# A change to a kernel

A Trainium2 kernel in Tile. Each change is traced through the code before it is run; then its result is given, and at the end why.

## The inputs

From the reference program:

~~~python
D_MODEL = 1024
BATCH = 1
SEQ = 1024
DEPTH = 1
CHUNK = 64
N_META = 16
EPS = 1e-6
POOL_GROUPS = 4
POOL_WINDOWS = (2, 4, 8, 16)
POOL_WIDTH = D_MODEL // 4
POOL_GDIM = POOL_WIDTH // POOL_GROUPS
CONV_WIDTH = D_MODEL // 4
CONV_KSIZE = 31
FOX_HEADS = 8
FOX_HEAD_DIM = 64
FOX_WIDTH = FOX_HEADS * FOX_HEAD_DIM
Q_BLOCK = 128
N_BRANCH = 3
IN_SPLITS = (POOL_WIDTH, CONV_WIDTH, CONV_WIDTH, FOX_WIDTH, FOX_WIDTH, FOX_WIDTH, FOX_HEADS, N_BRANCH * D_MODEL)
N_IN = sum(IN_SPLITS)
N_GROUPS = 4
EXPERTS_PER_GROUP = 4
N_EXPERTS = N_GROUPS * EXPERTS_PER_GROUP
TOP_K = 2
EXPERT_HIDDEN = D_MODEL // 4
MAX_STREAM_OFFSET = 4096
D_RNN = D_MODEL
LRU_BLOCK_W = 256
LRU_BLOCKS = D_RNN // LRU_BLOCK_W
CONV_W = 4
LRU_C = 8.0
MLA_HEADS = 16
V_HEAD = D_MODEL // MLA_HEADS
QK_NOPE = 64
QK_ROPE = 32
QK_HEAD = QK_NOPE + QK_ROPE
Q_LORA = 768
KV_LORA = 256
ROPE_THETA = 10000.0
N_BRANCH_2 = 2
IN_SPLITS_2 = (D_RNN, D_RNN, Q_LORA, KV_LORA, QK_ROPE, N_BRANCH_2 * D_MODEL)
def setup_inputs(seed=0):
    out = dict(first_inputs(seed))
    for name, value in second_inputs(seed + 1).items():
        if name != "x":
            out[name + "_2"] = value
    return out
def setup_inputs(seed=0):
    import zlib
    import numpy as np
    out = dict(_drawn_inputs(seed))
    spreads = {}
    factors = {'router_g_b': 3.791,
     'router_e_b': 6.258,
     'lru_ba_2': 54.642,
     'lru_bx_2': 33.655,
     'q_a_g_2': 4.033,
     'kv_a_g_2': 3.708,
     'q_norm_g_2': 4.871,
     'k_norm_g_2': 4.809,
     'router_group_b_2': 17.303,
     'router_expert_b_2': 13.926}
    for name, (base, spread) in spreads.items():
        noise = np.random.default_rng([zlib.crc32(name.encode()), seed]).standard_normal(out[name].shape)
        drawn = base * np.exp(spread * noise) if base else spread * noise
        out[name] = __import__('jax').numpy.asarray(drawn.astype(out[name].dtype))
    for name, factor in factors.items():
        out[name] = (out[name] * factor).astype(out[name].dtype)
    return out
~~~

## The kernel

This version passes the check below. Parts that the changes do not touch are left out, as marked.

~~~python
from contextlib import ExitStack
import numpy as np
import concourse.bass as bass
import concourse.tile as tile
from concourse import mybir
from concourse._compat import with_exitstack
F32 = mybir.dt.float32
F32R = mybir.dt.float32r
BF = mybir.dt.bfloat16
I32 = mybir.dt.int32
AF = mybir.ActivationFunctionType
OP = mybir.AluOpType
# ... lines 13 to 15 left out
T = 1024
D = 1024
NM = 16
# ... lines 19 to 32 left out
class Side:
# ... lines 34 to 36 left out
    def add(self, tag, gen, after=-1):
        self.q.append((tag, gen, after))
    def step(self):
        tag, gen, _ = self.q[0]
        try:
            v = next(gen)
# ... lines 43 to 61 left out
class Lay:
# ... lines 63 to 71 left out
    def most(self):
        best = 0
        for last in range(self.NP - 1, self.E):
            low = self.caps[last] + 1 if last >= self.NP else 0
            f = {0: 0}
            for p in range(last + 1):
                c, g = self.caps[p], {}
                least = low if p >= self.NP else 0
                for blocks in range(0, 9):
                    rows = max(least, c + 1 + 128 * (blocks - 1)) if blocks else least
                    if rows > T or (blocks == 0 and rows > c):
                        continue
                    for b, n in f.items():
                        k = b + blocks
                        if n + rows <= 2 * T and n + rows < g.get(k, 1 << 30):
                            g[k] = n + rows
# ... lines 88 to 90 left out
class Kern:
    def __init__(self, ctx, tc, A, out, dbg=None):
        self.ctx, self.tc, self.A, self.out, self.dbg_out = ctx, tc, A, out, dbg or {}
# ... lines 94 to 97 left out
        self.slab = ent(tc.tile_pool(name="slab", bufs=1))
# ... lines 99 to 103 left out
        self.LD, self.LS = 3, 1
# ... lines 105 to 107 left out
        return self.slab.tile([128, SLOT], dt, name="s4", tag="s4", bufs=42)
    def h(self, dt=F32):
        return self.slab.tile([128, 512], dt, name="s2", tag="s2", bufs=8)
# ... lines 111 to 116 left out
        return self.slab.tile([128, n], dt, name=f"{tag}{n}", tag=f"{tag}{n}", bufs=bufs)
# ... lines 118 to 143 left out
    def w_ahead(self):
        while self.wdma < min(len(self.wq), self.wi + self.LD + 1):
            self.w_emit(self.wdma)
            self.wdma += 1
        while self.wspl < min(self.wdma, self.wi + self.LS + 1):
# ... lines 149 to 161 left out
        ve, gp, A = self.ve, self.gp, self.A
# ... lines 163 to 214 left out
    def rstd_a(self, ss, n, width, rows=128):
        v, q = self.s(width)[:rows], self.s(width)[:rows]
# ... lines 217 to 228 left out
    def rstd(self, ss, n, width, rows=128):
        return self.rstd_b(*self.rstd_a(ss, n, width, rows))
# ... lines 231 to 266 left out
    def attn_max(self, H, half):
        qA, kA, KM, off = H["qA"], H["kA"], H["KM"], H["sh"]
        b1, b2 = (off + 384, off + 896) if off else (512, 1024)
        mx = self.MX[half][H["n"] % 2]
        for ii in range(4):
            i = 4 * half + ii
            end = off + 128 * (i + 1)
            ch = [(0, min(b1, end), 0)]
            if end > b1:
                ch.append((b1, min(b2, end), min(b1, end - 256)))
            if end > b2:
                ch.append((b2, end, end - 256))
            for j, (c0, c1, s0) in enumerate(ch):
                n = max(c1 - s0, 256)
                ps = self.p()
                last = j == len(ch) - 1
# ... lines 283 to 307 left out
    def attn_stream(self, units, side, lag=2):
        pend, later = [], []
        def pv(it):
            H, U, half, j, rows, c, pf, first, last = it
# ... lines 312 to 314 left out
            self.mm(o[:66, c:], H["v"](j)[:rows], pf[:rows, c:], first, last and not c)
# ... lines 316 to 323 left out
        for u, (tag, geth, half) in enumerate(units):
            side.unit = u
            side.ensure(tag)
            H = geth()
# ... lines 328 to 330 left out
            U = {}
            for n, j in enumerate(order):
                diag = j >= 4 * half
                start = 128 * j - sh - q0
                rows = min(128, q0 + 512 + sh - 128 * j)
# ... lines 336 to 339 left out
                ksl = slice(128 * j, 128 * j + rows)
                qsl = slice(q0 + c, q0 + 512)
                for i, (k, q, K) in enumerate(H["P"]):
                    self.mm(s[:rows, c:], k[:K, ksl], q[:K, qsl], i == 0,
                            i == len(H["P"]) - 1 and not (diag and H["mT"] is not None))
                if diag and H["mT"] is not None:
                    e = min(start + 128, 512)
                    self.mm(s[:rows, c:e], self.idb[:rows, :rows], H["mT"][:rows, 128 + c - start:128 + e - start],
# ... lines 348 to 350 left out
                self.ac.activation(pf[:rows, c:], s[:rows, c:], AF.Exp)
                if diag and H["mT"] is None:
                    self.ac.activation(pf[64:128, start:start + 64], self.zb[64:128, 0:1].to_broadcast([64, 64]), AF.Copy)
                pend.append((H, U, half, j, rows, c, pf, n == 0, n == len(order) - 1))
# ... lines 355 to 368 left out
    def pair_stream(self, units, side, lag):
        pend, later, blk = [], [], 0
        def pv(it):
            Hs, U, half, j, rows, c, pf, first, last = it
# ... lines 373 to 375 left out
            for hh, H in enumerate(Hs):
                self.te.matmul(o[64 * hh:64 * hh + 64, c:], H["v"](j)[:rows], pf[:rows, hh, c:],
# ... lines 378 to 386 left out
        for u, (tag, geth, half) in enumerate(units):
# ... lines 388 to 390 left out
            H = Hs[0]
# ... lines 392 to 395 left out
            for n, j in enumerate(order):
                diag = j >= 4 * half
                start = 128 * j - sh - q0
                rows = min(128, q0 + 512 + sh - 128 * j)
                c = max(0, start)
                ext = 256 - (512 - c) if 64 < 512 - c < 256 else 0
                ksl = slice(128 * j, 128 * j + rows)
                qsl = slice(q0 + c - ext, q0 + 512)
                pf = self.t()[:, :1024].rearrange("p (h q) -> p h q", h=2)
                for hh, H in enumerate(Hs):
                    s = self.p()
                    for i, (k, q, K) in enumerate(H["P"]):
                        self.mm(s[:rows, c - ext:], k[:K, ksl], q[:K, qsl], i == 0,
                                i == len(H["P"]) - 1 and not (diag and H["mT"] is not None))
                    if diag and H["mT"] is not None:
                        e, z = min(start + 128, 512), c - ext
                        self.mm(s[:rows, z:e], self.idb[:rows, :rows], H["mT"][:rows, 128 + z - start:128 + e - start],
                                False, True)
                    self.ac.activation(pf[:rows, hh, c:], s[:rows, c:], AF.Exp)
# ... lines 415 to 422 left out
                elif n == 1:
                    U["acc"] = acc = self.t()[:, :1024].rearrange("p (h q) -> p h q", h=2)
                    eng.tensor_copy(acc[:, :, :c], prev[:, :, :c])
                    eng.tensor_tensor(acc[:rows, :, c:], prev[:rows, :, c:], pf[:rows, :, c:], op=OP.add)
                    prev = None
                else:
                    eng.tensor_tensor(acc[:rows, :, c:], acc[:rows, :, c:], pf[:rows, :, c:], op=OP.add)
                pend.append((Hs, U, half, j, rows, c, pf, n == 0, n == len(order) - 1))
# ... lines 431 to 465 left out
        A = self.A
# ... lines 467 to 501 left out
    def u_one(self):
        A, te, ac, ve = self.A, self.te, self.ac, self.ve
# ... lines 504 to 516 left out
        self.LD, self.LS = 1, -1
# ... lines 518 to 520 left out
        self.LD = 3
# ... lines 522 to 540 left out
        self.LS = 0
        self.w_ahead()
        for k in range(8):
# ... lines 544 to 546 left out
            if k in (3, 5, 7):
                self.LS += 1
                self.w_ahead()
        P = None
        self.LS = 1
# ... lines 552 to 556 left out
        def rest():
            ss = self.s(4)
            for i in range(4):
                self.sumsq(xs[4 + i][:, :D], ss[:, i:i + 1])
                if i % 2:
                    yield
            r = self.rstd(ss, D, 4)
            for i in range(4):
                ve.tensor_scalar(xs[4 + i][:, :D], xs[4 + i][:, :D], r[:, i:i + 1], None, op0=OP.mult)
                if i % 2:
                    yield
            ps = self.p()
            for k in range(8):
                te.transpose(ps[:, k * NM:(k + 1) * NM], mt[:NM, k * 128:(k + 1) * 128], self.idn[:NM, :NM])
            for k in range(8):
                pk = ps[:, k * NM:(k + 1) * NM]
                ac.activation(self.uh[k][:, 0:NM], pk, AF.Copy, scale=g[:, k:k + 1])
                ve.scalar_tensor_tensor(self.ul[k][:, 0:NM], pk, g[:, k:k + 1], self.uh[k][:, 0:NM],
                                        op0=OP.mult, op1=OP.subtract)
            yield
            for k in range(8):
                ps = self.p()
                for i in range(4):
                    te.transpose(ps[:, i * 128:(i + 1) * 128], xs[4 + i][:, k * 128:(k + 1) * 128], self.idn)
                evac(k, ps, 1)
                if k % 4 == 3:
                    yield
        z = rest()
        for _ in v:
            next(z, None)
    def v_one(self):
        A, ve, ac = self.A, self.ve, self.ac
# ... lines 589 to 595 left out
        for grp, bs in ((0, (1, 2, 3)), (1, (1, 2, 3)), (0, (0,)), (1, (0,)), (0, (4, 5, 6, 7, 8)), (1, (4, 5, 6, 7, 8))):
            nc_, a = (264, 8) if grp == 0 else (256, 0)
            for b in bs:
                rows = 128 if b < 8 else NM
                cs = slice(b * 128, b * 128 + rows)
                p0 = self.p()
                for k in range(8):
# ... lines 603 to 605 left out
                    for u, w in ((uh, wh), (uh, wl), (ul, wh)):
                        f, e = k == 0 and u is uh and w is wh, k == 7 and u is ul
                        self.mm(p0[:rows, :nc_], u, w[:, o:o + nc_], f, e)
                o = (b % 2) * 528 + grp * 264
                hv = V[b // 2][:rows, o:o + 264].rearrange("p (h c) -> p h c", h=4)
                pv = p0[:rows, a:a + 256].rearrange("p (h c) -> p h c", h=4)
                ac.activation(hv[:, :, 0:64], pv, AF.Copy)
                self.gp.tensor_copy(hv[:, :, 64:66], self.one16[:rows, 0:4, :])
                if grp == 0:
                    ve.tensor_add(fg[:rows, b, :], p0[:rows, 0:8], bf[:rows, :])
# ... lines 616 to 619 left out
    def forget(self):
# ... lines 621 to 635 left out
        for b in range(9):
            rows = 128 if b < 8 else NM
            ps = self.p()
            self.te.transpose(ps[:8, :rows], lfv[:rows, b, :], self.idn[:rows, :rows])
            c0 = b * 128
            ac.activation(fr[:8, c0:c0 + rows], ps[:8, :rows], AF.Copy, scale=-1.0)
        F = self.t()
        on = self.t()
# ... lines 644 to 703 left out
    def prep_one(self, KQ, SE, h, half, Hs):
# ... lines 705 to 707 left out
        if half == 0:
            qA, qB, kA, kB = SE[h % 2]
            H = Hs[h] = dict(n=h, qA=qA, qS=qB, kA=kA, kS=kB, KM=66, KF=67, sh=NM, ad=AD1, mQ=self.mQ1, mT=self.mT1,
# ... lines 711 to 716 left out
        H = Hs[h]
# ... lines 718 to 731 left out
    def make_ys(self):
        self.ys = {}
        z = self.t()
        self.ve.memset(z, 0.0)
        for lay in self.lays:
            ys = self.ys[lay.E] = self.d([lay.RB + lay.MS * 128, D], F32, f"ys{lay.E}")
            for b in range(lay.MS):
                if b % 3 == 0:
                    yield
                self.sy.dma_start(ys[lay.RB + b * 128:lay.RB + (b + 1) * 128, :], z[:, :D])
    def attn_one(self):
# ... lines 743 to 761 left out
        for pr in range(4):
            if pr == 2:
                self.LD, self.LS = 1, 1
# ... lines 765 to 773 left out
            if pr == 0:
                fgt = self.forget()
                next(fgt)
            KQ[pr] = self.kq_one()
            next(fgt, None)
# ... lines 779 to 783 left out
    def attn_units(self, heads, prep, Hs, done):
# ... lines 785 to 791 left out
        for n, h in enumerate(heads):
            def geth(h=h, end=n == len(heads) - 1):
                H = Hs[h]
                if end:
                    self.LD, self.LS = 3, 1
# ... lines 797 to 809 left out
    def pair_units(self, pairs, prep, Hs, done):
# ... lines 811 to 816 left out
        def ready(n, hs):
            late = []
            def go(x):
                v = next(x[1], None)
# ... lines 821 to 824 left out
                late.append([PUT, *x[1:]])
                return max(v, 0)
            for half in range(2):
                for g, tag in [(prep(h, half), None) for h in hs] + [
                        (mx(h, half), (n, half) if h % 2 else None) for h in hs]:
                    for v in g:
                        if v < 0:
                            late.append([PUT, g, tag])
                            break
                        yield v
                        for x in late:
                            x[0] -= 1
                        if late and late[0][0] <= 0:
                            v = go(late.pop(0))
                            if v:
                                yield v
            while late:
                yield -1
                go(late.pop(0))
        units = []
        for n in range(pairs):
            hs = (2 * n, 2 * n + 1)
            def geth(hs=hs, n=n):
                if n == pairs - 1:
                    self.LD, self.LS = 3, 1
# ... lines 850 to 859 left out
        A, ac, ve = self.A, self.ac, self.ve
# ... lines 861 to 893 left out
        A, ac, ve, cw = self.A, self.ac, self.ve, self.cw
# ... lines 895 to 942 left out
    def pool_one(self):
        A, ac, ve = self.A, self.ac, self.ve
# ... lines 945 to 947 left out
        L = NM + T
        for c in range(2):
# ... lines 950 to 956 left out
            for w in (2, 4, 8, 16)[:2 + 2 * c]:
                self.gp.tensor_tensor(oth[:, lo + step:L], cur[:, lo + step:L], cur[:, lo:L - step], op=OP.add)
# ... lines 959 to 961 left out
                for g in range(2):
                    if (2, 4, 8, 16)[2 * c + g] == w:
                        gs = slice(g * 64, g * 64 + 64)
                        ve.scalar_tensor_tensor(df[gs, :T], oth[gs, NM:L], 1.0 / w, a[gs, NM:L],
# ... lines 966 to 982 left out
    def merge_one(self):
# ... lines 984 to 991 left out
        def branch(W, o, ys, nk, g, first, m):
            pa, pb = self.ytile(W, o, ys, nk)
# ... lines 994 to 1009 left out
        for m in range(8):
            next(zero, None)
            next(zero, None)
# ... lines 1013 to 1033 left out
    def ytile(self, W, o, ys, nk):
        wh, wl = W
        pa, pb = self.p(), self.p()
        for k in range(nk):
            ks = slice(o + k * 128, o + k * 128 + 128)
            for w, j in ((wh, 0), (wh, 1), (wl, 0)):
                f, e = k == 0 and w is wh and j == 0, k == nk - 1 and w is wl
                self.mm(pa, w[:, ks], ys[k][j][:, 0:512], f, e)
                self.mm(pb, w[:, ks], ys[k][j][:, 512:1024], f, e)
# ... lines 1043 to 1045 left out
    def mix_load(self, wr_g, wr_e, br_g, br_e, g_ffn, E):
        R = 4 + E
# ... lines 1048 to 1060 left out
    def mix_ahead(self, ks):
        self.st = []
        self.mix_st(0, ks)
        self.LD, self.LS = 3, 1
        self.w_ahead()
    def mix_out(self, resid, g_ffn, lay, tag, kept=None):
        ac, ve, te = self.ac, self.ve, self.te
        E = lay.E
        R = 4 + E
        rw, rb, gc = self.mw
        self.mw = None
        L = self.slab.tile([128, 8, 36], F32, name="L", tag="L", bufs=1)
        vs = self.d([T, D], F32, "vs" + tag)
# ... lines 1074 to 1079 left out
        def router(todo):
            vs = []
            for i, h, r in todo:
# ... lines 1083 to 1089 left out
                vs.append(vT)
            yield
            ps = self.p()
            n = len(vs) * 128
            for j, vT in enumerate(vs):
# ... lines 1095 to 1097 left out
            vs = vT = None
# ... lines 1099 to 1102 left out
            for j, (i, h, r) in enumerate(todo):
                te.transpose(ps[:, j * 64:j * 64 + R], lt[:R, j * 128:j * 128 + 128], self.idn[:R, :R])
                ve.scalar_tensor_tensor(L[:, i, :R], ps[:, j * 64:j * 64 + R], r, rb[:, :R], op0=OP.mult, op1=OP.add)
# ... lines 1106 to 1130 left out
            if k == 5:
                self.mix_st(0, [7])
            if k < 6:
                prep(k + 2)
            for i in range(G):
                step(k, i, P[i])
            if k in (0, 3) and tail:
                tail.pop(0)()
        tail, self.st = None, []
        self.mix_st(1, range(8))
        gb = self.t()
        self.bcast(g_ffn, D, gb)
        ve.tensor_tensor(rw[:, :, :R], rw[:, :, :R], gc[:, :, None].to_broadcast([128, 8, R]), op=OP.mult)
        rest = []
        def evac(i, p0, p1):
            h = self.hk[i]
            rs = slice(i * 128, i * 128 + 128)
            ve.tensor_add(h[:, 0:512], h[:, 0:512], p0)
            ve.tensor_add(h[:, 512:1024], h[:, 512:1024], p1)
            if kept is not None:
                self.gp.dma_start(kept[rs, :], h[:, :D])
                self.hk[i] = None
            v = self.t()
            if i == 7:
                self.gp.tensor_tensor(v[:, :D], h[:, :D], gb[:, :D], op=OP.mult)
                yield
            ss = self.s(1)
            self.sumsq(h[:, :D], ss)
            if i == 7:
                yield
            r = self.rstd(ss, D, 1)
            if i == 7:
                pend[0][2] = r
                yield
            if i == 7:
                v, hg = self.t(), v
                ac.activation(v[:, :D].rearrange("t (k p) -> t k p", k=8), hg[:, :D].rearrange("t (p k) -> t k p", k=8),
                              AF.Copy, scale=r)
            else:
                ve.scalar_tensor_tensor(v[:, :D].rearrange("t (k p) -> t k p", k=8),
                                        h[:, :D].rearrange("t (p k) -> t k p", k=8), r,
                                        gb[:, :D].rearrange("t (p k) -> t k p", k=8), op0=OP.mult, op1=OP.mult)
            self.gp.dma_start(vs[rs, :], v[:, :D])
            if i < 7:
                pend.append((i, h, r))
            yield
        row(G)
        next(evac(0, *P.pop(0)))
        for i in range(G, 8):
            n = (0, 2, 2, 2, 1)[i - G]
            todo, pend = router(pend[:n]) if n else None, pend[n:]
            if i < 7:
                row(i + 1)
            ps = self.p(), self.p()
            for k in range(8):
# ... lines 1186 to 1195 stand in the diff
                    part(k, nxt)
                if i == 4 and k == 3 or i == 3 and k == 7:
                    next(evac(i - 2, *P.pop(0)))
                if i == 7:
                    W[k] = mg[k] = None
            if i == 3:
                mg, self.st = nxt, None
                nxt = None
            todo = None
            if i == 4:
                R_ = self.route_new(lay)
            last = self.hk[i]
            ev = evac(i, *ps)
            next(ev)
            ps = None
            if i == 5:
                ch = self.choose(L, lay, 0, 4, R_)
                next(ch)
        pend.append([7, last, None])
# ... lines 1215 to 1231 stand in the diff
        return vs, self.route(L, lay, R_, tag)
    def choose(self, L, lay, t0, t1, R):
        ac, ve, te = self.ac, self.ve, self.te
        W = 192
        E, n = lay.E, t1 - t0
        EG = E // 4
        arena, at = self.t(), [0]
        def mk(*shape):
            w = n * int(np.prod(shape))
            t = arena[:, at[0]:at[0] + w]
            at[0] += w
            if len(shape) == 1:
                return t.rearrange("p (a b) -> p a b", b=shape[0])
            if len(shape) == 2:
                return t.rearrange("p (a b c) -> p a b c", b=shape[0], c=shape[1])
            return t
        def bc(x, m):
            return x[:, :, None].to_broadcast([128, n, m])
        def red(x, op, o=None):
            o = mk() if o is None else o
            ve.tensor_reduce(o, x, axis=AX.X, op=op)
            return o
        def first(x, m, k, oh):
            io = self.io[:, None, :k].to_broadcast([128, n, k])
            e = mk(k)
            ve.tensor_tensor(e, x, bc(m, k), op=OP.is_equal)
            ve.scalar_tensor_tensor(e, io, float(-k), e, op0=OP.add, op1=OP.mult)
            i = red(e, OP.min)
            ve.scalar_tensor_tensor(oh, io, float(-k), bc(i, k), op0=OP.add, op1=OP.is_equal)
            return oh
        ts = slice(t0, t1)
        gl = L[:, ts, 0:4]
        ohg = first(gl, red(gl, OP.max, R["gm"][:, ts]), 4, mk(4))
        es4 = mk(4, EG)
        ve.tensor_tensor(es4, L[:, ts, 4:4 + E].rearrange("p t (g j) -> p t g j", g=4),
                         ohg[:, :, :, None].to_broadcast([128, n, 4, EG]), op=OP.mult)
        es = red(es4.rearrange("p t g j -> p t j g"), OP.add, mk(EG))
        ohs = [first(es, red(es, OP.max, R["m1"][:, ts]), EG, mk(EG))]
        ve.scalar_tensor_tensor(es, ohs[0], NEG, es, op0=OP.mult, op1=OP.add)
        ohs.append(first(es, red(es, OP.max, R["m2"][:, ts]), EG, mk(EG)))
        for k in range(2):
            ve.tensor_tensor(R["A"][:, k, ts, :].rearrange("p t (g j) -> p t g j", g=4),
                             ohg[:, :, :, None].to_broadcast([128, n, 4, EG]),
                             ohs[k][:, :, None, :].to_broadcast([128, n, 4, EG]), op=OP.mult)
        ve.tensor_tensor(R["Ab"][:, ts, :], R["A"][:, 0, ts, :], R["A"][:, 1, ts, :], op=OP.add)
        for t in range(t0, t1):
            ve.tensor_tensor(R["S"][:, t + 1, :], R["S"][:, t, :], R["Ab"][:, t, :], op=OP.add)
        if t1 == 8:
            ve.tensor_copy(R["S"][:, 9, :], R["S"][:, 8, :])
        yield
        cum = self.p()
        te.matmul(cum[:, :n * E], self.onesb, R["S"][:, ts, :].rearrange("p t e -> p (t e)"), start=True, stop=False)
        te.matmul(cum[:, :n * E], self.upper, R["Ab"][:, ts, :].rearrange("p t e -> p (t e)"), start=False, stop=True)
        bt = self.slab.tile([128, 2 * SLOT], BF, name="s4", tag="s4", bufs=42)
        C2 = bt[:, :4 * n * E].rearrange("p (k t c e) -> p k t c e", k=2, t=n, c=2)
# ... lines 1287 to 1294 left out
            ve.tensor_tensor(C2[:, k, :, 1, :], R["A"][:, k, ts, :], bc(self.tid[:, ts], E), op=OP.mult)
# ... lines 1296 to 1302 left out
    def route_new(self, lay):
        E, sm, ve, gp = lay.E, self.slab, self.ve, self.gp
        R = {}
# ... lines 1306 to 1325 left out
        for src, dst in ((self.io[:, :E], R["kb"]), (pm, R["kc"])):
            gp.tensor_scalar(dst, src, float(-lay.NP), -131072.0, op0=OP.add, op1=OP.mult)
# ... lines 1328 to 1330 left out
        while p < E:
            q = p
            while q < E and lay.caps[q] == lay.caps[p]:
                q += 1
            gp.memset(R["cap"][:, p:q], float(lay.caps[p]))
            gp.tensor_scalar(R["base"][:, p:q], self.io[:, p:q], float(-p), float(lay.caps[p]),
                             op0=OP.add, op1=OP.mult)
            gp.tensor_scalar(R["base"][:, p:q], R["base"][:, p:q], float(lay.base[p]), None, op0=OP.add)
            p = q
        return R
    def route(self, L, lay, R, tag):
        ve, te = self.ve, self.te
        E, W, sm = lay.E, 192, self.slab
# ... lines 1344 to 1367 left out
        r = dict(lay=lay, idx=idx)
        R["ix"] = None
        r["gen"] = self.route_rest(L, lay, R, tag, r, tr, ar, bt)
        return r
    def route_rest(self, L, lay, R, tag, r, tr, ar, bt):
        ac, ve, te, gp = self.ac, self.ve, self.te, self.gp
        E, MS, RB = lay.E, lay.MS, lay.RB
# ... lines 1375 to 1408 left out
        at = self.t()
# ... lines 1410 to 1433 left out
        slot = sm.tile([128, 16], I32, name="slot", tag="slot", bufs=1)
# ... lines 1435 to 1450 left out
        R1 = self.slab.tile([128, 2 * SLOT], BF, name="s4", tag="s4", bufs=42)[:, :2048]
# ... lines 1452 to 1464 left out
        ve.scalar_tensor_tensor(ixf, ps[:, MS:2 * MS], 128.0, ixf, op0=OP.mult, op1=OP.add)
        lix = sm.tile([128, MS], I32, name="lix", tag="lix", bufs=1)
        ve.tensor_copy(lix, ixf)
        ps = None
        yield
        cw = sm.tile([128, 16], F32, name="cw", tag="cw", bufs=1)
        dg = mk(32).rearrange("p (t g) -> p t g", g=4)
        ve.tensor_tensor(dg, L[:, :, 0:4], R["gm"][:, :, None].to_broadcast([128, 8, 4]), op=OP.subtract)
        ac.activation(dg, dg, AF.Exp)
        pg, d, q = (mk(8) for j in range(3))
        ve.tensor_reduce(pg, dg, axis=AX.X, op=OP.add)
        ve.reciprocal(pg, pg)
        ve.tensor_sub(d, R["m2"], R["m1"])
        ac.activation(d, d, AF.Exp)
        ve.tensor_scalar(q, d, 1.0, None, op0=OP.add)
        ve.reciprocal(q, q)
        ve.tensor_mul(cw[:, 0:8], pg, q)
        ve.tensor_mul(cw[:, 8:16], cw[:, 0:8], d)
        yield
        cmp = self.t()[:, :MS * E].rearrange("p (a b) -> p a b", b=E)
        ve.tensor_tensor(cmp, tab[:, 3, None, :].to_broadcast([128, MS, E]),
                         self.io[:, :MS, None].to_broadcast([128, MS, E]), op=OP.is_le)
        ei, p4 = mk(MS), mk(1)
        ve.tensor_reduce(ei, cmp, axis=AX.X, op=OP.add)
        ve.tensor_scalar(ei, ei, float(E - 1), None, op0=OP.min)
        yield
        wf = mk(6 * MS).rearrange("p (m c) -> p m c", c=6)
        ve.tensor_scalar(p4, self.pcol, 4.0, None, op0=OP.mult)
        for kk in range(6):
            ve.tensor_scalar(wf[:, :, kk], ei, 512.0 if kk < 4 else 256.0, float(kk) if kk < 4 else 128.0 * (kk - 4),
                             op0=OP.mult, op1=OP.add)
        ve.tensor_scalar(wf[:, :, 0:4], wf[:, :, 0:4], p4, None, op0=OP.add)
        ve.tensor_scalar(wf[:, :, 4:6], wf[:, :, 4:6], self.pcol, None, op0=OP.add)
        wi = sm.tile([128, MS, 6], I32, name="wi" + tag, tag="wi" + tag, bufs=1)
        ve.tensor_copy(wi, wf)
        r.update(slot=slot, nr=nr, lix=lix, cw=cw, wi=wi)
    def plan_moe(self, w1, w3, w2, lay, box):
        a1 = w1.rearrange("e (p kk k) h -> e kk p (k h)", kk=4, k=2)
        a3 = w3.rearrange("e (p kk k) h -> e kk p (k h)", kk=4, k=2)
        a2 = w2.rearrange("e (k p) d -> e k p d", k=2)
        lo, hi, al = (lambda t: t[:, 0:512]), (lambda t: t[:, 512:1024]), (lambda t: t[:, 0:1024])
        val = {}
        def src(a, p, k):
            if p < lay.NP:
                return a[p, k]
            def go(dst):
                if p not in val:
                    val.clear()
                    val[p] = self.nc.values_load(
                        box["r"]["idx"][0:1, 2, p:p + 1], engines=[mybir.EngineType.SP], min_val=0, max_val=lay.E - 1)
                self.sy.dma_start(dst, a[bass.ds(val[p], 1), k].rearrange("o p f -> (o p) f"))
            return go
        for p in lay.order:
            for kk in range(4):
# ... lines 1519 to 1525 stand in the diff
        ys = self.ys[lay.E]
        X, Hn, HT, XG, WK = {}, {}, {}, {}, {}
        def gather(b):
            XG[b] = []
            for j, (s, n) in enumerate(lay.units(b)):
                x = self.t()
                gp.indirect_dma_start(out=x[:n, :D], out_offset=None, in_=vs,
                                      in_offset=bass.IndirectOffsetOnAxis(ap=r["idx"][:n, j, b:b + 1], axis=0))
                XG[b].append((x[:n], self.idn[:n, :n], s, n))
        def xT(b):
            X[b] = []
            for x, idn, s, n in XG.pop(b):
                if n <= small:
                    xx = self.t(F32R)[:, :16 * n].rearrange("p (k j n) -> p k j n", k=8, j=2)
                    ps = self.p()
                    for k in range(8):
                        te.transpose(ps[:, k * n:(k + 1) * n], x[:, k * 128:(k + 1) * 128], idn)
                    pv = ps[:, :8 * n].rearrange("p (k n) -> p k n", k=8)
                    ac.activation(xx[:, :, 0, :], pv, AF.Copy)
                    ve.tensor_sub(xx[:, :, 1, :], pv, xx[:, :, 0, :])
                    X[b].append((xx, None, s, n))
                    continue
                xh, xl = self.t(F32R), self.t(F32R)
                m = 512 // n
                for q in range(0, 8, m):
                    ps, w = self.p(), min(m, 8 - q) * n
                    for k in range(q, min(q + m, 8)):
                        te.transpose(ps[:, (k - q) * n:(k - q + 1) * n], x[:, k * 128:(k + 1) * 128], idn)
                    sl = slice(q * n, q * n + w)
                    ac.activation(xh[:, sl], ps[:, :w], AF.Copy)
                    ve.tensor_sub(xl[:, sl], ps[:, :w], xh[:, sl])
                X[b].append((xh, xl, s, n))
        def up(b):
            U = X.pop(b)
            P = [self.p() for _ in U]
            for kk in range(4):
                wh, wl = self.w()
                next(gen, None)
                for k in range(2):
                    for ps, (xh, xl, s, n) in zip(P, U):
                        c = 2 * kk + k
                        if xl is None:
                            ops = [(xh[:, c].rearrange("p j n -> p (j n)"), w) for w in (wh, wl)]
                        else:
                            ops = [(x[:, c * n:(c + 1) * n], w) for x, w in ((xh, wh), (xh, wl), (xl, wh))]
                        m = 2 * n if xl is None else n
                        for j, (x, w) in enumerate(ops):
                            rhs = w[:, :1024].rearrange("p (w k h) -> p w k h", w=2, k=2)[:, :, k, :]
                            te.matmul(ps[:m].rearrange("p (w h) -> p w h", w=2), x, rhs,
                                      start=c == 0 and j == 0, stop=c == 7 and j == len(ops) - 1)
            Hn[b] = []
            for ps, (_, xl, s, n) in zip(P, U):
                h = self.h()
                if xl is None:
# ... lines 1580 to 1584 left out
                    ac.activation(h[:n, 0:256], ps[:n, 0:256], AF.Silu)
                    ve.tensor_mul(h[:n, 256:512], h[:n, 0:256], ps[:n, 256:512])
                Hn[b].append((h, s, n))
        def hT(b):
            HT[b] = []
            for h, s, n in Hn.pop(b):
                ps = self.p()
                for k in range(2):
                    te.transpose(ps[:, k * n:(k + 1) * n], h[:n, 256 + k * 128:256 + (k + 1) * 128], self.idn[:n, :n])
                t = self.h(F32R)
                tv = t.rearrange("p (k j n) -> p k j n", k=2, j=2)[:, :, :, :n]
                if n <= small:
                    tv = t[:, :4 * n].rearrange("p (k j n) -> p k j n", k=2, j=2)
                pv = ps[:, 0:2 * n].rearrange("p (k n) -> p k n", k=2)
                ac.activation(tv[:, :, 0, :], pv, AF.Copy)
                ve.tensor_sub(tv[:, :, 1, :], pv, tv[:, :, 0, :])
                t = tv
                HT[b].append((t, s, n))
        def down(b):
            W = WK.pop(b)
            for t, s, n in HT.pop(b):
                p0, p1 = self.p(), self.p()
                for k in range(2):
                    wh, wl = W[k]
                    if n <= small:
                        m, ops = 2 * n, [(t[:, k].rearrange("p j n -> p (j n)"), w) for w in (wh, wl)]
                    else:
                        hh, hl = t[:, k, 0, :], t[:, k, 1, :]
                        m, ops = n, ((hh, wh), (hh, wl), (hl, wh))
                    for j, (a, w) in enumerate(ops):
                        f, e = k == 0 and j == 0, k == 1 and j == len(ops) - 1
                        self.mm(p0[:m], a, w[:, 0:512], f, e)
                        self.mm(p1[:m], a, w[:, 512:1024], f, e)
                y = self.t()
                for ps, o in ((p0, 0), (p1, 512)):
                    if n <= small:
                        ac.activation(y[:n, o:o + 512], ps[n:2 * n], AF.Copy)
                        ve.tensor_add(y[:n, o:o + 512], ps[:n], y[:n, o:o + 512])
                    else:
                        ac.activation(y[:n, o:o + 512], ps[:n], AF.Copy)
                gp.dma_start(ys[s:s + n, :], y[:n, :D])
        O = lay.order
        gen = r.pop("gen")
        gather(O[0])
        gather(O[1])
        self.LS = MLP
        self.w_ahead()
        self.LS, self.LD = MLS, MLD[lay.E]
        xT(O[0])
        for i, b in enumerate(O):
            if i + 2 < len(O):
                gather(O[i + 2])
            if i + 1 < len(O):
                xT(O[i + 1])
# ... lines 1639 to 1649 stand in the diff
                down(O[i - 1])
        hT(O[-1])
        down(O[-1])
        return ys
    def moe_rest(self, r, vs, ys, w1, w3, w2):
        ac, ve, te, gp = self.ac, self.ve, self.te, self.gp
        lay = r["lay"]
        g1 = w1.rearrange("e (p kk k) h -> (e p kk) (k h)", kk=4, k=2)
        g3 = w3.rearrange("e (p kk k) h -> (e p kk) (k h)", kk=4, k=2)
        g2 = w2.rearrange("e r d -> (e r) d")
        def gather(dst, src, ix):
            gp.indirect_dma_start(out=dst, out_offset=None, in_=src,
                                  in_offset=bass.IndirectOffsetOnAxis(ap=ix, axis=0))
        n = r["n"]
        with self.tc.For_i(0, n, 1) as i:
            ix, wx = self.s(1, I32, tag="lx", bufs=1), self.s(6, I32, tag="lw", bufs=1)
            ve.tensor_copy(ix, r["lix"][:, bass.ds(i, 1)])
            ve.tensor_copy(wx, r["wi"][:, bass.ds(i, 1), :].rearrange("p o c -> p (o c)"))
            x = self.t()
            gather(x[:, :D], vs, ix[:, 0:1])
            xh, xl = self.t(F32R), self.t(F32R)
            for q in range(2):
                ps = self.p()
                for k in range(4):
                    kk = 4 * q + k
                    te.transpose(ps[:, k * 128:(k + 1) * 128], x[:, kk * 128:(kk + 1) * 128], self.idn)
                self.split(ps, xh[:, q * 512:q * 512 + 512], xl[:, q * 512:q * 512 + 512])
            ps = self.p()
            for kk in range(4):
                st, wh, wl = self.t(), self.t(F32R), self.t(F32R)
                gather(st[:, 0:512], g1, wx[:, kk:kk + 1])
                gather(st[:, 512:1024], g3, wx[:, kk:kk + 1])
                self.split(st[:, :D], wh[:, :D], wl[:, :D])
                for k in range(2):
                    ks = slice((2 * kk + k) * 128, (2 * kk + k) * 128 + 128)
                    for a, w in ((xh, wh), (xh, wl), (xl, wh)):
                        te.matmul(ps.rearrange("p (w h) -> p w h", w=2), a[:, ks],
                                  w[:, :1024].rearrange("p (w k h) -> p w k h", w=2, k=2)[:, :, k, :],
                                  start=kk == 0 and k == 0 and a is xh and w is wh,
                                  stop=kk == 3 and k == 1 and a is xl)
            h = self.h()
            ac.activation(h[:, 0:256], ps[:, 0:256], AF.Silu)
            ve.tensor_mul(h[:, 256:512], h[:, 0:256], ps[:, 256:512])
            ps = self.p()
            for k in range(2):
                te.transpose(ps[:, k * 128:(k + 1) * 128], h[:, 256 + k * 128:256 + (k + 1) * 128], self.idn)
            t = self.h(F32R)
            self.split(ps[:, 0:256], t[:, 0:256], t[:, 256:512])
            p0, p1 = self.p(), self.p()
            for k in range(2):
                st, wh, wl = self.t(), self.t(F32R), self.t(F32R)
                gather(st[:, :D], g2, wx[:, 4 + k:5 + k])
                self.split(st[:, :D], wh[:, :D], wl[:, :D])
                hh, hl = t[:, k * 128:k * 128 + 128], t[:, 256 + k * 128:256 + k * 128 + 128]
# ... lines 1704 to 1710 left out
            self.sy.dma_start(ys[bass.ds(i * 128 + lay.RB, 128), :], y[:, :D])
    def fetch(self, i, r, ys):
        t = []
        for k in range(2):
            y = self.t()
            self.gp.indirect_dma_start(out=y[:, :D], out_offset=None, in_=ys,
# ... lines 1717 to 1727 left out
        A = self.A
# ... lines 1729 to 1764 left out
    def join(self, r, ys):
        A, ve, ac, te = self.A, self.ve, self.ac, self.te
# ... lines 1767 to 1769 left out
        for i in range(AH):
            F[i] = self.fetch(i, r, ys)
        self.LS = self.LD = 3
        W = [self.w()]
        self.LS = self.LD = 0
# ... lines 1775 to 1783 left out
        late = []
        def flush():
            while late:
                sumsq(*late.pop(0))
        def first():
            for i in range(8):
# ... lines 1790 to 1796 left out
                late.append((h[:, :D], ss[:, c:c + 1]))
# ... lines 1798 to 1801 left out
                late.append((y0[:, :D], ss[:, 2 + c:3 + c]))
                X[i] = y0
                h = y0 = y1 = None
                if i + AH < 8:
                    F[i + AH] = self.fetch(i + AH, r, ys)
# ... lines 1807 to 1828 left out
        def step(g, n=1):
            for _ in range(n):
                next(g, None)
# ... lines 1832 to 1835 left out
        def give(L):
            for j in range(4):
                x = self.t()
                o = 4 if j < 2 else 0
                ac.activation(x[:, o:o + 512], L[j], AF.Copy)
                self.pre.append(x)
        def turn(p, L):
# ... lines 1843 to 1856 left out
            if p == 2:
                give(L)
# ... lines 1859 to 1882 left out
        for p in range(4):
# ... lines 1884 to 1900 left out
            if p == 2:
                self.LD = 3
                self.w_ahead()
            if p == 3:
                self.LS, self.LD = 1, 3
# ... lines 1906 to 1914 left out
        A, ac, ve = self.A, self.ac, self.ve
# ... lines 1916 to 2039 left out
    def rotary(self):
        A, ac, ve, lt = self.A, self.ac, self.ve, self.lt
# ... lines 2042 to 2052 left out
        ang = next(an)
# ... lines 2054 to 2061 left out
        for shift in (0.25, 0.0):
            k = next(an)
# ... lines 2064 to 2066 left out
            r = next(an)
# ... lines 2068 to 2073 left out
            o = next(an)
# ... lines 2075 to 2087 left out
    def latents(self):
        A, ac, ve = self.A, self.ac, self.ve
# ... lines 2090 to 2094 left out
        for c in range(6):
            pa, pb = self.projT(self.w())
            if c == 5:
                W = [self.w(), self.w()]
                self.LD, self.LS = 1, 0
# ... lines 2100 to 2138 left out
        for i in range(8):
# ... lines 2140 to 2151 left out
            if i == 3:
                f0 = fin(0)
                next(f0)
# ... lines 2155 to 2163 left out
            if i == 5:
                next(f0, None)
        W = self.uh = self.ul = None
        self.LD, self.LS = 5, 3
        self.w_ahead()
        f1 = fin(1)
        next(f1)
# ... lines 2171 to 2197 left out
    def q_kv(self):
# ... lines 2199 to 2203 left out
        pend, at = [], []
# ... lines 2205 to 2303 left out
        def ready(g, ip):
            for _ in range(KH[4 * g + ip]):
                if next(h0, 0) < 0:
# ... lines 2307 to 2312 left out
        for ip, _ in enumerate(query(0)):
            if ip == 1:
                next(self.kv_fin, None)
# ... lines 2316 to 2320 left out
        for _ in query(1):
            next(b, None)
        self.RL2 = self.sums()
        h0 = heads()
        for g in (2, 3):
            for ip, _ in enumerate(query(g)):
                if g == 2 and ip == 2:
                    self.LD, self.LS = 5, 3
                if g == 2 and ip == 3:
                    self.LD, self.LS = 2, 1
# ... lines 2331 to 2336 left out
        self.LD, self.LS = 2, 1
        self.v2 = [self.t() for _ in range(8)]
        prev = None
        for g in range(1, 4):
# ... lines 2341 to 2344 left out
            for ip, _ in enumerate(a):
                next(b, None)
# ... lines 2347 to 2351 left out
        while not at:
            next(h0)
        for p in (2, 3):
            SE[p] = self.sets(96, 97)
        def rest(h0=h0, k=stage2(3, prev)):
            yield from h0
            yield from k
        a = b = h0 = None
        self.kv_last = rest()
# ... lines 2361 to 2368 left out
    def prep_two(self, RW, SE, h, half, Hs):
        ac, ve = self.ac, self.ve
        pr, hh = divmod(h, 2)
        if half == 0:
            qA, qB, kA, kB = SE[h % 4]
            H = Hs[h] = dict(n=h, qA=qA, qB=qB, kA=kA, kB=kB, KM=96, KF=97, sh=0, ad=AD2, mQ=None, mT=None,
# ... lines 2375 to 2378 left out
        H = Hs[h]
# ... lines 2380 to 2394 left out
        raw = None
        if hh:
            del RW[(pr, half)]
            if pr < 7:
                self.raw_two(RW, pr + 1, half)
    def attn_two(self):
        ve, gp = self.ve, self.gp
        self.ms = self.d([8, 128, T], F32, "ms")
        Y, (Hs, RW, SE), RL = {}, self.a2, self.RL2
        self.a2 = self.RL2 = None
        def done(half, pv, acc, c):
            if half == 0:
                Y[c] = (self.t(), [])
            y, accs = Y[c]
            self.ac.activation(y[:, half * 512:half * 512 + 512], pv, AF.Copy)
            accs.append(acc)
            if not half:
                if c == 7:
                    self.mix_ahead(range(6))
                return ()
            Y.pop(c)
            ya, g1 = self.t(), self.t()
            self.sy.dma_start(ya[:, :T], self.yas[c])
            self.sy.dma_start(g1[:, :T], self.g1s[c])
            def fin():
                self.attn_norm(y, RL[c % 2][1], y)
                if c == 0:
                    self.dbg("yb2", y[:, :T])
                ve.tensor_tensor(y[:, :T], y[:, :T], g1[:, :T], op=OP.mult)
                gp.tensor_tensor(y[:, :T], y[:, :T], ya[:, :T], op=OP.add)
                gp.dma_start(self.ms[c], y[:, :T])
            return self.attn_tail(accs, RL[c % 2], fin)
        self.pair_units(8, lambda h, half: self.prep_two(RW, SE, h, half, Hs), Hs, done)
        self.v2 = None
    def run(self):
        A = self.A
        l1, l2 = self.lays = (
            Lay(2, [192] * 9 + [128] * 7, [0, 1, 9, 2, 10, 3, 4, 11, 5, 12, 6, 13, 7, 14, 8, 15], 64),
            Lay(3, [128] * 3 + [192] + [128] * 3 + [96] * 4 + [80] * 6 + [64] * 10 + [48] * 5, list(range(32)), 0))
        b1, b2 = {}, {}
        self.plan_one()
        self.plan_moe(A["exp_w1"][0], A["exp_w3"][0], A["exp_w2"][0], l1, b1)
        self.plan_two()
        self.plan_moe(A["w_gate_2"][0], A["w_up_2"][0], A["w_down_2"][0], l2, b2)
        self.consts()
        self.u_one()
        self.dbg("uT0", self.uh[0].bitcast(F32)[:, NM:NM + T])
        self.attn_one()
        self.LD, self.LS = 3, 1
        self.dbg("yc0", self.ycs[0])
        self.conv_pool_in()
        self.mix_load(A["router_g"][0], A["router_e"][0], A["router_g_b"][0], A["router_e_b"][0],
                      A["norm2_g"][0], 16)
        self.merge_one()
        self.uh = self.ul = None
        vs, b1["r"] = self.mix_out(A["x"][0], A["norm2_g"][0], l1, "1")
        def gains():
            self.fg = (self.bcast(A["final_g"], D, self.t()), self.col(A["norm_mix_g_2"][0], 8))
        ys = self.moe(b1["r"], vs, gains)
        self.moe_rest(b1["r"], vs, ys, A["exp_w1"][0], A["exp_w3"][0], A["exp_w2"][0])
        self.LS, self.LD = 1, 3
        self.join(b1["r"], ys)
        self.lru()
        self.LD, self.LS = 2, 2
        self.latents()
        self.LD, self.LS = 5, 3
        self.mix_load(A["router_group_w_2"][0], A["router_expert_w_2"][0], A["router_group_b_2"][0],
                      A["router_expert_b_2"][0], A["norm_ffn_g_2"][0], 32)
        self.q_kv()
        self.attn_two()
        kept = self.d([T, D], F32, "kept")
        vs, b2["r"] = self.mix_out(self.x2, A["norm_ffn_g_2"][0], l2, "2", kept)
        def rows():
# ... lines 2468 to 2475 stand in the diff
            self.sy.dma_start(self.out[0][i * 128:(i + 1) * 128, :], h[:, :D])
            if i + 6 < 8:
                F[i + 6] = self.fetch(i + 6, b2["r"], ys)
@with_exitstack
def tile_two_blocks(ctx, tc, args, out, dbg=None):
    Kern(ctx, tc, args, out, dbg).run()
_INS = ["x", "meta", "norm1_g", "w_in", "b_forget", "pool_w", "pool_b", "pool_scale", "conv_w", "conv_b",
        "conv_ln_g", "conv_ln_b", "w_out_a", "w_out_b", "w_out_c", "w_o", "norm2_g", "router_g", "router_g_b",
        "router_e", "router_e_b", "exp_w1", "exp_w3", "exp_w2", "final_g", "positions_2", "norm_mix_g_2", "w_in_2",
        "conv_w_2", "conv_b_2", "lru_wa_2", "lru_ba_2", "lru_wx_2", "lru_bx_2", "lru_lambda_2", "q_a_g_2", "w_uq_2",
        "kv_a_g_2", "w_ukv_2", "q_norm_g_2", "k_norm_g_2", "w_out_2", "norm_ffn_g_2", "router_group_w_2",
        "router_group_b_2", "router_expert_w_2", "router_expert_b_2", "w_gate_2", "w_up_2", "w_down_2"]
def kernel(**inputs):
    import concourse.bacc as _bacc
    from concourse.bass_utils import run_bass_kernel_spmd as _run
    nc = _bacc.Bacc("TRN2", target_bir_lowering=False, num_devices=1)
    arrays, args = {}, {}
    for name in _INS:
        a = np.ascontiguousarray(inputs[name])
        arrays[f"in_{name}"] = a
        args[name] = nc.dram_tensor(f"in_{name}", a.shape, mybir.dt.from_np(a.dtype), kind="ExternalInput").ap()
    out = nc.dram_tensor("out_0", (1, T, D), F32, kind="ExternalOutput").ap()
    with tile.TileContext(nc) as tc:
        tile_two_blocks(tc, args, out)
    r = _run(nc, [arrays], core_ids=[0])
    return r.results[0]["out_0"]
~~~

## The check

Each version is built for the chip and then run in the instruction-level simulator with its race detector on. The run must end, and the outputs must be finite and agree with the reference within bounds. A version can fail by a data race, a semaphore race, a deadlock, NaN or inf, wrong values, a read of memory that it has not written, or a refusal by the build. The simulator fills memory that was never written with NaN and refuses most reads of bytes that still belong to an earlier tile. Tile gives a tile its slot at its first write; tiles of one tag take their slots in the order in which the code first writes them, while other ready work may be reordered; a deadlock over slots is found when the kernel is built.

## Change 1, to the kernel above

~~~diff
--- before.py
+++ after.py
@@ -1186,10 +1186,10 @@
                 step(k, i, ps)
                 if n and k in ((1, 2, 3) if i == 7 else (1, 4, 6)):
                     next(todo, None)
-                if i == 6 and k in (4, 7):
+                if i == 6 and k in (4, 7) or i == 7 and k in (4, 6):
                     next(ch, None)
-                if i == 7 and k == 3:
-                    ch = self.choose(L, lay, 4, 7, R_)
+                if i == 7 and k == 0:
+                    ch = self.choose(L, lay, 4, 6, R_)
                     next(ch)
                 if i == 3:
                     mg[k] = None
@@ -1215,17 +1215,15 @@
         todo = router(pend)
         next(todo)
         next(ev)
-        next(ch)
         next(ev)
         for _ in todo:
             pass
-        c7 = self.choose(L, lay, 7, 8, R_)
+        c7 = self.choose(L, lay, 6, 8, R_)
         next(ev)
         next(c7)
         self.LS, self.LD = 0, 6 * lay.NP - 1
         pend = todo = ev = last = None
         self.w_ahead()
-        next(ch, None)
         next(c7)
         next(c7, None)
         ch = c7 = None
@@ -1519,7 +1517,7 @@
                 self.w_add([(lo, src(a1, p, kk)), (hi, src(a3, p, kk))], 1024)
             for k2 in range(2):
                 self.w_add([(al, src(a2, p, k2))], 1024, k2 == 1)
-    def moe(self, r, vs, late, rest=None):
+    def moe(self, r, vs, late=None):
         ac, ve, te, gp = self.ac, self.ve, self.te, self.gp
         lay = r["lay"]
         small = lay.small
@@ -1639,11 +1637,10 @@
             if i:
                 hT(O[i - 1])
             if i == len(O) - 1:
+                self.LS, self.LD = 2, 4
+                if late:
+                    late()
                 r["n"] = self.nc.values_load(r["nr"][0:1, 0:1], min_val=0, max_val=lay.MS)
-                if rest:
-                    rest(r, ys)
-                self.LS, self.LD = 2, 4
-                late()
             up(b)
             WK[b] = [self.w() for _ in range(2)]
             if i:
@@ -2468,8 +2465,8 @@
             self.hk = [self.t() for _ in range(8)]
             for i, h in enumerate(self.hk):
                 self.sy.dma_start(h[:, :D], kept[i * 128:(i + 1) * 128, :])
-        ys = self.moe(b2["r"], vs, rows, lambda r, ys: self.moe_rest(
-            r, vs, ys, A["w_gate_2"][0], A["w_up_2"][0], A["w_down_2"][0]))
+        ys = self.moe(b2["r"], vs, rows)
+        self.moe_rest(b2["r"], vs, ys, A["w_gate_2"][0], A["w_up_2"][0], A["w_down_2"][0])
         F = {i: self.fetch(i, b2["r"], ys) for i in range(6)}
         for i in range(8):
             h = self.combine(i, b2["r"], F.pop(i))
~~~

### Trace

1. Hunks, in the diff's order.
 - `mix_out` loop: `next(ch, None)` also runs at i == 7, k in (4, 6). The second `choose` covers rows 4 and 5 and starts at k == 0, not rows 4 to 6 at k == 3. It touches `L`, `R_`, an `s4` arena and `bt`, and one PSUM tile `cum`.
 - `mix_out` tail: two advances of `ch` go, and `c7` covers rows 6 and 7 instead of 7.
 - `moe` signature: `late=None`, and `rest` goes.
 - `moe` last iteration: `LS, LD` and `late()` come before `values_load`, and the `rest` call goes.
 - `run`: the second `moe_rest` follows `moe`.

2. Which rows of `L` exist at i == 7, k == 0? The tuple `(0, 2, 2, 2, 1)[i - G]` over range(G, 8) has five entries, so G = 3. `evac(0)` gives pend [0].
 - i = 3: k == 7 runs `evac(1)`, then the end runs evac 3. pend is [0, 1, 3].
 - i = 4: the router takes [0, 1]. k == 3 runs `evac(2)`, the end runs evac 4. pend is [3, 2, 4].
 - i = 5: the router takes [3, 2]. evac 5 follows. pend is [4, 5].
 - i = 6: the router takes [4, 5] and is advanced at k = 1, 4, 6. evac 6 follows. pend is [6].
 - i = 7: the router takes [6], advanced at k = 1, 2, 3.
 Does the router write `L` within three advances? The original calls `choose(L, lay, 4, 7, R_)` at i == 7, k == 3, right after the third advance, and that call reads `L[:, 6]`. So three advances must reach `te.transpose(...)` and the `L[:, i, :R]` write. Rows 4 and 5 are therefore written in the code by i = 6, k = 6, before k = 0 of i = 7. The dependency is read-after-write on a tile, which the tile layer orders.

3. Is the first generator complete when `ch` is rebound? `choose(L, lay, 0, 4, R_)` gets its first `next` at the end of i = 5, then `next(ch, None)` at i = 6, k = 4 and k = 7. That is three advances. The original `ch` for (4, 7) also got three: k == 3, the bare `next(ch)`, and `next(ch, None)`. `c7` also gets three. The body past the first `yield` is partly left out, but three advances serve every call in the passing code. The new `choose(4, 6)` gets k = 0, 4 and 6, three again. At k = 0 the advance condition stands above the creation, and k = 0 is not in (4, 6), so nothing is advanced twice. No part of `choose` is dropped.

4. The running sum. `R["S"][:, t + 1, :]` takes `R["S"][:, t, :]` plus `R["Ab"][:, t, :]`.
 - Call (0, 4): writes S[1] to S[4].
 - Call (4, 6): reads S[4], writes S[5] and S[6]; `cum` reads S[4:6] and Ab[4:6].
 - Call (6, 8): reads S[6], writes S[7] and S[8]; `t1 == 8` holds, so S[9] is copied; `cum` reads S[6:8].
 Each row is covered once, and 0-4, 4-6, 6-8 leave no gap. The running sums see the same addends in the same order, so the values stay as before.

5. Does `c7` find rows 6 and 7? Row 6 is finished at i = 7, k = 3. Row 7 is in `todo = router(pend)`, drained by `for _ in todo: pass` before `c7` is made. The removed bare `next(ch)` stood between two `next(ev)`; `ev` and `todo` still get their own advances: `next(todo)`, `next(ev)`, `next(ev)`, the drain, `next(ev)`. `evac(7)` yields after the multiply, after `sumsq`, after `pend[0][2] = r`, and at the end: one `next` in the loop and three after, which is four. The list `[7, last, None]` is appended before `pend[0][2] = r` runs, and the drain unpacks it after. That closes.

6. Do the shapes fit? The arena size scales with n. n = 4 is already used for both layouts, so n = 2 fits. `bt[:, :4 * n * E]` at n = 2, E = 32 is 256 elements against 512 at n = 4. `cum[:, :n * E]` is 64 columns of 512. `self.tid[:, ts]` with `bc` gives [128, 2, E], matching `C2`'s slice. The slices `R["gm"][:, ts]` are 2 wide and match the reduction result.

7. Can the earlier arena lock the 42 `s4` slots? The arena's first write moves ahead of the tiles of `router([6])`, which then wait behind it. The arena's inputs are L rows 4 and 5, whose tiles are earlier. If all slots are taken, `W[k]` and `mg[k]` must free; their last readers are the matmuls of `step(k, 7, ps)`, and those up to k == 2 depend on weights already loaded and on `ps`, not on the arena. No cycle shows. `bt` at k = 4 comes after row 6's router tiles, and its holders free the same way. The exact slot census is in left-out lines.

8. PSUM: at i = 7, k = 4 the matmul pair `ps` is open, and `cum` is one more tile. The router of row 6 has ended at k = 3. At i = 6 the same `cum` was taken with a two-row router still running, so pressure here is lower. `P` has been emptied by i = 4. `cum` uses its own tile, and two live tiles never share a bank, so its `start=True` matmul cannot clear bits under the open accumulation; the Trainium skill's page on PSUM says a first matmul clears bits over the whole 2 KiB bank in the quadrants it writes.

9. `moe` for block one: `late` is `gains`, which reads only inputs and allocates its tiles. `values_load` after it reads `r["nr"]`. `gen` has been advanced four times per `up`, in 15 earlier trips, so `nr` is set as before; 31 trips in block two. `LS, LD = 2, 4` merely moves over `values_load`; no weight emission lies between except whatever `late()` does, and `gains` and `rows` request no weights.

10. Block two: `rows` sets `self.hk` to eight tiles loaded from `kept`. Who writes `kept`? `self.gp.dma_start(kept[rs, :], h[:, :D])` in `mix_out`, all eight rows, earlier. Formerly `rows` ran after the loop and before the last `up(b)`; now it runs before that same `up(b)`, so the pressure of the last block is unchanged.

11. Block two's `moe_rest` now runs with `hk` (8 slots) alive instead of the last block's X, the previous block's weights `WK` and the prefetched weights. One trip of its loop needs x, xh, xl, then three tiles per weight step, plus y: within 34 left. The weight queue ends with block two's experts, so no prefetch is held. Block one already enters the loop this way, with prefetched weights and the gains tile.

12. Is `r["n"]` valid there? It is loaded on all engines before the last `up(b)` and used by `For_i` after `down(O[-1])`. Block one has the same gap, with the same dynamic weight loads (p ≥ NP) in its queue. Was a wait removed with `rest`? `ys` writes in the loop cover `i * 128 + lay.RB`, and the blocks write `ys[s:s + n, :]`; `fetch` reads `ys` after both. The loop still precedes `F = {...}`. The name `ys` returned by `moe` is the same `self.ys[lay.E]`.

13. Call forms: `self.moe(b1["r"], vs, gains)` binds `late`; `moe_rest(b2["r"], vs, ys, w_gate, w_up, w_down)` matches `(r, vs, ys, w1, w3, w2)`, in the order the lambda gave. No leftover use of `rest` remains in `moe`.

14. Weighing. The riskiest new access is the read of `L[:, 4:6]` at i == 7, k == 0. It closes on the router's third advance at i == 6, k == 6. Next is slot pressure from the earlier arena, with no cycle visible. Everything else is a reordering of independent work. The forecast is that the version builds and agrees with the reference, with some doubt left for the left-out slot census.

Verdict before the run: it passes the check (chance of passing: 86 in 100).

### Result

The version passed the check. It also gave the right result on a Trainium2 chip.

## Why change 1 passed

A near version deadlocked:

~~~text
DeadlockException: Deadlock detected!
Tile s4_9489 (needed by I-9473, BassTileLoopBlock from kernel.py::1664) is waiting for a slot of tag 's4' (without tag= or offset=, a tile's tag is its name) of pool 'slab' (bufs=42); only 25 of that tag's slots are held (by s4_5938, s4_5940, s4_5942, s4_6185, s4_6205, s4_6317, s4_6477, s4_6623, s4_9319, s4_9320, s4_9360, s4_9363, s4_9364, s4_9377, s4_9379, s4_9380, s4_9393, s4_9395, s4_9396, s4_9417, s4_9419, s4_9420, s4_9423, s4_9425, s4_9426), but this control-flow block can't start until as many are free as its body uses.
If the tiles on a line above must be live at the same time, raise bufs= for their tag or give some of them another tag.
[cut]
~~~

From that version to this one:

~~~diff
--- before.py
+++ after.py
@@ -1187,8 +1187,8 @@
                 if n and k in ((1, 2, 3) if i == 7 else (1, 4, 6)):
                     next(todo, None)
-                if i == 6 and k in (4, 7):
+                if i == 6 and k in (4, 7) or i == 7 and k in (4, 6):
                     next(ch, None)
-                if i == 7 and k == 3:
-                    ch = self.choose(L, lay, 4, 7, R_)
+                if i == 7 and k == 0:
+                    ch = self.choose(L, lay, 4, 6, R_)
                     next(ch)
                 if i == 3:
@@ -1216,9 +1216,8 @@
         next(todo)
         next(ev)
-        next(ch)
         next(ev)
         for _ in todo:
             pass
-        c7 = self.choose(L, lay, 7, 8, R_)
+        c7 = self.choose(L, lay, 6, 8, R_)
         next(ev)
         next(c7)
@@ -1226,5 +1225,4 @@
         pend = todo = ev = last = None
         self.w_ahead()
-        next(ch, None)
         next(c7)
         next(c7, None)
@@ -1520,5 +1518,5 @@
             for k2 in range(2):
                 self.w_add([(al, src(a2, p, k2))], 1024, k2 == 1)
-    def moe(self, r, vs, late, rest=None):
+    def moe(self, r, vs, late=None):
         ac, ve, te, gp = self.ac, self.ve, self.te, self.gp
         lay = r["lay"]
@@ -1640,9 +1638,8 @@
                 hT(O[i - 1])
             if i == len(O) - 1:
+                self.LS, self.LD = 2, 4
+                if late:
+                    late()
                 r["n"] = self.nc.values_load(r["nr"][0:1, 0:1], min_val=0, max_val=lay.MS)
-                if rest:
-                    rest(r, ys)
-                self.LS, self.LD = 2, 4
-                late()
             up(b)
             WK[b] = [self.w() for _ in range(2)]
@@ -2451,6 +2448,6 @@
         def gains():
             self.fg = (self.bcast(A["final_g"], D, self.t()), self.col(A["norm_mix_g_2"][0], 8))
-        ys = self.moe(b1["r"], vs, gains, lambda r, ys: self.moe_rest(
-            r, vs, ys, A["exp_w1"][0], A["exp_w3"][0], A["exp_w2"][0]))
+        ys = self.moe(b1["r"], vs, gains)
+        self.moe_rest(b1["r"], vs, ys, A["exp_w1"][0], A["exp_w3"][0], A["exp_w2"][0])
         self.LS, self.LD = 1, 3
         self.join(b1["r"], ys)
~~~

The riskiest edit moves the second `moe_rest`, whose `For_i` is scheduled as one unit. The message gives the rule: the block "can't start until as many are free as its body uses".

The printed body makes 21 `self.t()` calls: 3 for `x, xh, xl`, 12 in the `kk` loop and 6 in the `k` loop. `y` is likely a 22nd.

The near version ran `rest(r, ys)` for block one inside `moe`, before the last `up(b)` and `down`. There 25 of 42 slots were held, leaving 17. Eight holders have low ids and are likely `hk`: block one passes no `kept`, so `self.hk[i] = None` is skipped and `join` still needs the rows. The other 17 are likely the last `X` and weight tiles, whose readers, `up(b)` and `down`, follow the loop in the code. Nothing could release them first.

The passing kernel kept the call inside `moe` only for block two, where `kept` had freed `hk` and `late()` reloaded it after `rest`.

Change 1 reloads `hk` before the loop, but calls `self.moe_rest(b2["r"], vs, ys, ...)` after `down(O[-1])`. The last `X` and `WK` tiles have had their readers by then, and no planned weights follow. Eight rows leave 34 slots, less any residents not printed.

The regrouped `choose` calls still cover rows 0–4, 4–6 and 6–8, each with three advances.

The trace in hindsight. Step 11 decided it: `hk` "(8 slots) alive instead of the last block's X", with 34 slots left. It named the right resource and the right order, but did not total the body (21 printed `self.t()` calls, likely 22) or state that the loop needs them all free at once. 

The recount agrees elsewhere: G = 3, three advances per `choose`, four `next` calls on `evac(7)`, and 15 and 31 earlier `up` trips.

Step 7 left the `s4` census to unseen lines, and step 12's "loaded on all engines" was a guess. The pass settles that this build found no slot cycle and that `n` served the loop. The trace named no second fault.

To carry over. When a change moves a Tile `For_i` relative to code that holds slots of the tag its body uses, count the tiles whose last reader follows the loop and cannot be reordered ahead of it. For a body like this one, whose tiles of that tag are all its own and fewer than `bufs`, the rest of `bufs` must cover the whole body before the block can start.
